# A change to a kernel

A Trainium2 kernel in Tile. Each change is traced through the code before it is run; then its result is given, and at the end why.

## The inputs

From the reference program:

~~~python
D_MODEL = 4096
BATCH = 1
SEQ = 256
DEPTH = 1
MIX_WIDTH = D_MODEL
CONV_WIDTH_CH = MIX_WIDTH // 2
ATTN_HEADS = 16
HEAD_DIM = 128
ATTN_WIDTH = ATTN_HEADS * HEAD_DIM
CONV_KERNEL = 31
DILATED_PATTERNS = ((128, 1), (512, 4), (2048, 16))
ATTN_BLOCK = 128
REL_BUCKETS = 32
REL_MAX_DISTANCE = 1024
NORM_EPS = 1e-6
LN_EPS = 1e-5
NEG_INF = -1e30
IN_SPLITS = (CONV_WIDTH_CH, CONV_WIDTH_CH, CONV_WIDTH_CH,
             ATTN_WIDTH, ATTN_WIDTH, ATTN_WIDTH, ATTN_WIDTH)
IN_WIDTH = sum(IN_SPLITS)
kernel_name = "hybrid_conformer_conv_dilated_window_attn_encoder"
_drawn_inputs = setup_inputs
def setup_inputs(seed: int = 0) -> dict:
    key = jax.random.key(seed)
    ks = jax.random.split(key, 12)
    f32 = jnp.float32
    x = jax.random.normal(ks[0], (BATCH, SEQ, D_MODEL), f32)
    norm_g = 1.0 + 0.02 * jax.random.normal(ks[1], (DEPTH, D_MODEL), f32)
    w_in = jax.random.normal(ks[2], (DEPTH, D_MODEL, IN_WIDTH), f32) * D_MODEL ** -0.5
    q_norm_g = 1.0 + 0.02 * jax.random.normal(ks[3], (DEPTH, HEAD_DIM), f32)
    k_norm_g = 1.0 + 0.02 * jax.random.normal(ks[4], (DEPTH, HEAD_DIM), f32)
    rel_bias = 0.5 * jax.random.normal(ks[5], (REL_BUCKETS, ATTN_HEADS), f32)
    conv_w = jax.random.normal(ks[6], (DEPTH, CONV_KERNEL, CONV_WIDTH_CH), f32) * CONV_KERNEL ** -0.5
    conv_b = 0.02 * jax.random.normal(ks[7], (DEPTH, CONV_WIDTH_CH), f32)
    conv_ln_g = 1.0 + 0.02 * jax.random.normal(ks[8], (DEPTH, CONV_WIDTH_CH), f32)
    conv_ln_b = 0.02 * jax.random.normal(ks[9], (DEPTH, CONV_WIDTH_CH), f32)
    w_out = jax.random.normal(ks[10], (DEPTH, MIX_WIDTH, D_MODEL), f32) * MIX_WIDTH ** -0.5
    return {"x": x, "norm_g": norm_g, "w_in": w_in, "q_norm_g": q_norm_g, "k_norm_g": k_norm_g,
            "rel_bias": rel_bias, "conv_w": conv_w, "conv_b": conv_b, "conv_ln_g": conv_ln_g,
            "conv_ln_b": conv_ln_b, "w_out": w_out}
def setup_inputs(seed=0):
    import zlib
    import numpy as np
    out = dict(_drawn_inputs(seed))
    spreads = {}
    factors = {'norm_g': 7.086,
     'q_norm_g': 8.0,
     'k_norm_g': 8.0,
     'conv_b': 5.978,
     'conv_ln_g': 8.0,
     'conv_ln_b': 8.0}
    for name, (base, spread) in spreads.items():
        noise = np.random.default_rng([zlib.crc32(name.encode()), seed]).standard_normal(out[name].shape)
        drawn = base * np.exp(spread * noise) if base else spread * noise
        out[name] = __import__('jax').numpy.asarray(drawn.astype(out[name].dtype))
    for name, factor in factors.items():
        out[name] = (out[name] * factor).astype(out[name].dtype)
    return out
~~~

## The kernel

This version passes the check below. Parts that the changes do not touch are left out, as marked.

~~~python
import math
from collections import deque
from contextlib import ExitStack
import numpy as np
import concourse.bass as bass
import concourse.tile as tile
from concourse import mybir
from concourse._compat import with_exitstack
F32 = mybir.dt.float32
F32R = mybir.dt.float32r
AF = mybir.ActivationFunctionType
ALU = mybir.AluOpType
AX = mybir.AxisListType
P = 128
S = 256
D = 4096
KT = D // P
NH = 16
DH = 128
CW = 2048
TAPS = 31
MID = TAPS // 2
NORM_EPS = 1e-6
LN_EPS = 1e-5
SCALE = DH ** -0.5
NEG = -1e30
RB = 32
NDEL = 2 * S
PRODUCT = 227
FILL, SAVED = ((0.97, 0.85), (1.0, 0.97)), (700, 1500)
RAW = 3
LANDING = 8500
QUEUED = 2000
SETTLED = 3000
CP_MIN = 900
C4 = 16
X_LOAD = {0: 12, 1: 16, 3: 20, 5: 24, 6: 28}
X_SQUARE = {4: 4, 5: 0, 6: 8, 7: 12, 8: 16, 9: 20, 10: 24, 11: 28}
N_SPLIT, N_WAIT = 10, 3
EVAC_TABLE = {"conv": AF.Sigmoid, "agv": AF.Silu, "gate": AF.Silu}
C_VAL, C_GLU, C_GATE, C_Q, C_K, C_V, C_AG = (2048 * i for i in range(7))
GROUPS = [("conv", cb, C_GLU + 512 * cb, C_VAL + 512 * cb) for cb in range(4)]
# ... lines 43 to 48 left out
N_IN = len(GROUPS)
GROUPS += [("out", og, 1024 * og, 1024 * og + 512) for og in range(4)]
FUSED_IN = range(1, 9)
SUMS = (2, 4, 6, 8, 10, 12, 13)
FUSED = [SUMS if g in FUSED_IN else () for g in range(N_IN)]
# ... lines 54 to 57 left out
ORDERS = N_IN * [range(16)]
ORDERS += [(8, 9, 10, 11, 12, 13, 14, 0, 15, 1, 4, 2, 5, 3, 6, 7)]
ORDERS += 3 * [(8, 9, 0, 10, 1, 11, 2, 12, 3, 13, 4, 14, 5, 6, 15, 7)]
W_SLOTS, W_MORE = 4, 4
VECS = {"conv_b": 0, "ln_g": 16, "ln_b": 32, "q_g": 48, "k_g": 49}
def _relative():
    bucket, pattern = np.zeros(NDEL, np.int64), np.zeros(NDEL, np.float32)
    half, exact, dmax = RB // 2, RB // 4, 1024
    for m in range(NDEL):
# ... lines 67 to 70 left out
        else:
# ... lines 72 to 75 left out
            )
            b = min(b, half - 1)
        b += half if d > 0 else 0
        bucket[m] = b
# ... lines 80 to 82 left out
NONE, ONE, TWO = ((0, 0),), ((1, 0),), ((0, 2), (1, 0))
class Lane:
    def __init__(self, width, engines=(0, 1)):
        self.gens = deque()
        self.width = width
        self.engines = engines
    def add(self, gen):
        self.gens.append(gen)
    def step(self, left, spend):
        spent = 0
        for gen in list(self.gens)[: self.width]:
            if any(left[i] <= 0 for i in self.engines):
                break
            try:
                cost = next(gen) or 0
            except StopIteration:
                self.gens.remove(gen)
                continue
            cost = cost if isinstance(cost, tuple) else (cost, 0)
            spend(*cost)
# ... lines 103 to 115 left out
):
    nc = tc.nc
    xs = x[0].rearrange("(s p) d -> p s d", p=P)
    state = {"side": "side", "taps": True, "held": 0}
    const = ctx.enter_context(tc.tile_pool(name="const", bufs=1))
    sb = ctx.enter_context(tc.tile_pool(name="sb", bufs=1))
    ps = ctx.enter_context(tc.tile_pool(name="ps", bufs=1, space=bass.MemoryType.PSUM))
    def t4(name):
        return sb.tile([P, 4, 256], F32, tag="c4", bufs=C4, name=name)
    def t2(name):
        return sb.tile([P, 512], F32, tag="t2", bufs=5, name=name)
    def h2(name):
        return t2(name).rearrange("p (a b) -> p a b", a=2)
    def side(name):
        state["held"] += 1
        return ps.tile([P, 512], F32, tag=state["side"], bufs=4, name=name)
    ones = const.tile([P, P], F32, name="ones")
    nc.vector.memset(ones, 1.0 / CW)
    def rsqrt(src, shape, mul, eps, name, wait=True):
        n = int(np.prod(shape[1:]))
        tag, bufs = ("rs_small", 6) if n <= 32 else ("rs_big", 5)
        width = [P, S + 2] if tag == "rs_big" else shape
        v, r, t = (
            sb.tile(width, F32, tag=tag, bufs=bufs, name=name + i)[:, : shape[1]] for i in "vrt"
        )
        cost = 160 + n
        nc.vector.tensor_scalar(v, src, mul, eps, op0=ALU.mult, op1=ALU.add)
        yield cost
        if wait:
            yield from settled()
        nc.scalar.activation(r, v, AF.Sqrt)
        yield 0, 1400 + n
        if wait:
            yield from settled()
        nc.vector.reciprocal(r, r)
        nc.vector.tensor_mul(t, r, r)
        yield 3 * cost
        nc.vector.tensor_mul(t, t, v)
        nc.vector.tensor_scalar(t, t, -0.5, 1.5, op0=ALU.mult, op1=ALU.add)
        nc.vector.tensor_mul(r, r, t)
        yield 3 * cost
        return r
    warm = const.tile([P, 1], F32, name="warm")
    first_x = const.tile([P, KT + S], F32, name="first_x")
    g_cols = first_x[:, 0:KT]
    vec_cols = const.tile([P, 50], F32, name="vec_cols")
    def col(nm, i=0):
        return vec_cols[:, VECS[nm] + i : VECS[nm] + i + 1]
    n_pairs = KT // 2
    groups, n_in = GROUPS, N_IN
    NG = len(groups)
    left, now = [0, 0], [0]
    def spend(dve, act=0):
        left[0] -= dve
        left[1] -= act
    def landing(more=0):
        end = now[0] + LANDING + more
        while now[0] < end:
            yield
    def settled():
        end = now[0] + SETTLED
        while now[0] < end:
            yield
    def credit(ns):
        for i in range(2):
            left[i] += FILL[state["taps"]][i] * ns
        now[0] += ns
    raw_tiles = {}
    def load_pair(j, cuts=(0, 2048), between=None):
        g, jj = divmod(j, n_pairs)
        if g >= NG:
            return
        jj = ORDERS[g][jj]
        if groups[g][0] == "out":
            jj = (jj + n_pairs // 2) % n_pairs
        rt = sb.tile([P, 2048], F32, tag="raw", bufs=RAW, name=f"raw{j}")
# ... lines 192 to 197 left out
    def new_pair(j, nm):
        return [
            sb.tile([P, 2, S], F32R, tag=f"x{part}", bufs=n_pairs, name=f"{nm}{part}{j}")
            for part in "hl"
        ]
    raw_pairs = {}
    xT = {}
    def load_xT(k0, n, queue, tile_=None, at=0):
        t = t4(f"xT{k0}") if tile_ is None else tile_
        queue.dma_start(
            t[:, at : at + n, :].rearrange("p a b -> p (a b)"),
            x_cols[:, KT + S * k0 : KT + S * (k0 + n)],
        )
        for i in range(n):
            xT[k0 + i] = t[:, at + i, :]
        return t
    x_tiles = {}
    def sum_squares():
        total = t4("squares")
        for i, k0 in enumerate(X_SQUARE.values()):
            t = t4(f"sq{k0}") if i else total
            if k0:
                nc.scalar.activation(t, x_tiles[k0], AF.Square)
            else:
                nc.scalar.activation(t[:, 0, :], xT[0], AF.Square)
                nc.scalar.activation(t[:, 1:, :], x_tiles[0][:, :3, :], AF.Square)
            spend(0, 1055)
            yield
            if i:
                nc.vector.tensor_add(total, total, t)
                spend(1225)
        total = flat(total)
# ... lines 230 to 235 left out
    def split_x(k):
        j, i = divmod(k, 2)
        if j not in raw_pairs:
            raw_pairs[j] = new_pair(j, "x")
        h, l = (t[:, i, :] for t in raw_pairs[j])
        src = xT[k]
        nc.scalar.activation(h, src, AF.Copy, scale=g_cols[:, k : k + 1])
        nc.vector.scalar_tensor_tensor(
            l, src, g_cols[:, k : k + 1], h.bitcast(F32), op0=ALU.mult, op1=ALU.subtract
        )
        xh[k], xl[k] = h, l
        spend(480, 500)
# ... lines 248 to 273 left out
    def both(j):
        k0 = 2 * j // 4 * 4
        return x_tiles[k0][:, 2 * j - k0 : 2 * j - k0 + 2, :] if k0 else None
    split_gens = deque()
    def split_more(forced=False):
        for gen in list(split_gens)[: 2 if forced else N_SPLIT]:
            if left[0] <= 0 and not forced:
                break
            cost = next(gen, None)
            if cost is None:
                split_gens.remove(gen)
            else:
                spend(*(cost if isinstance(cost, tuple) else (cost,)))
    def x_sums(j):
        yield from block_sums(
            j, src_of=xT, parts=(xnh, xnl), out=xsum, name="xs", small=j in SUMS[5:]
        )
    def block_sums(j, src_of, parts, out, name, small=False):
        a11, a21, a12, a22 = (by_block(src_of[2 * j + k])[:, s] for k in range(2) for s in range(2))
        t = t2(f"{name}_{j}")
        s1, s2, s3, s4 = (
            t[:, P * i : P * i + P].rearrange("p (a i) -> p a i", a=4) for i in range(4)
        )
        nc.vector.tensor_sub(s1, a21, a22)
        nc.vector.tensor_sub(s2, s1, a11)
        yield 580
        nc.vector.tensor_sub(s3, a11, a21)
        nc.vector.tensor_add(s4, a12, s2)
        yield 580
        if small:
            both = [sb.tile([P, 512], F32R, tag="toep", bufs=4, name=f"{name}p{j}{i}") for i in "hl"]
        else:
            both = sb.tile([P, 2, 512], F32R, tag="c4", bufs=C4, name=f"{name}p{j}")
            both = both[:, 0], both[:, 1]
        nc.scalar.copy(both[0], t)
        yield 0, 620
        nc.vector.tensor_sub(both[1], t, both[0].bitcast(F32))
        names = {f"s{i + 1}": [b[:, P * i : P * i + P] for b in both] for i in range(4)}
        names["a11"] = [m[2 * j][:, :P] for m in parts]
        names["a12"] = [m[2 * j + 1][:, :P] for m in parts]
        names["a22"] = [m[2 * j + 1][:, P:] for m in parts]
        out[j] = names
        yield 690
    def by_block(ap):
        if len(ap.shape) == 3:
            return ap.rearrange("p t (s a i) -> p (t s) a i", s=2, a=4)
        return ap.rearrange("p (s a i) -> p s a i", s=2, a=4) if len(ap.shape) == 2 else ap
    def finish_rstd(total):
        pm = side("rms")
        nc.tensor.matmul(pm[:, :S], ones, total, start=True, stop=True)
        for i in range(2):
            nc.tensor.matmul(
                pm[:, S + i : S + i + 1], total[:, P * i : P * i + P], ones[:, 0:1],
                start=True, stop=True,
            )
        yield
        steps = rsqrt(pm[:, : S + 2], [P, S + 2], CW / D, NORM_EPS, "rx", wait=False)
        cost = next(steps)
        state["held"] -= 1
        yield cost
        r = yield from steps
        state["rstd_row"] = r[:, :S]
        state["rstd"] = [r[:, S + i : S + i + 1] for i in range(2)]
    gqk = const.tile([P, 1], F32, name="gqk")
    wT = const.tile([P, 16, TAPS], F32, name="wT")
    bias_dram = tc.dram_tile([NH, NDEL], F32, name="bias_dram")
    def setup_gen():
        for _ in range(8):
            yield
        nc.sync.dma_start(vec_cols, vecs)
        nc.sync.dma_start(wT.rearrange("p a b -> p (a b)"), conv_w)
        for _ in range(4):
            yield
        nc.vector.tensor_mul(gqk, col("q_g"), col("k_g"))
        yield
        tb = t4("tb").rearrange("p a b -> p (a b)")[0:NH, :]
        nc.sync.dma_start(tb, bias_rows)
        for _ in range(4):
            yield
        nc.vector.tensor_add(tb[:, :NDEL], tb[:, :NDEL], tb[:, NDEL:])
        nc.sync.dma_start(bias_dram, tb[:, :NDEL])
        yield 600
    def woven(ap):
        return ap.rearrange("p (a b) -> p b a", a=2)
    def twice(ap):
        return bass.AP(tensor=ap.tensor, offset=ap.offset, ap=[ap.ap[0], [0, 2], *ap.ap[1:]])
    aT, cT, mixA = {}, {}, {}
    conv_ready = {}
    def to_dram(srcs, n, name):
        ds = []
        for i, src in enumerate(srcs):
            ds.append(tc.dram_tile([P, 4 * n], F32, name=f"{name}d{i}"))
            nc.gpsimd.dma_start(ds[i], src)
        return ds
    def from_dram(ds, dsts, n):
        for d, dst in zip(ds, dsts):
            for b in range(4):
                nc.gpsimd.dma_start(
                    dst[32 * b : 32 * b + 32, :].rearrange("p (a n) -> p a n", a=4),
                    bass.AP(
                        tensor=d.tensor,
                        offset=d.offset + b * n,
                        ap=[[4 * n, 32], [P * n, 4], [1, n]],
                    ),
                )
    def through_dram(srcs, dsts, n, name, more=QUEUED):
        ds = to_dram(srcs, n, name)
        yield from landing(more - QUEUED)
        from_dram(ds, dsts, n)
        yield from landing(more)
    def flat(tile_):
        return tile_.rearrange("p a b -> p (a b)")
    def turn_blocks(tiles, name):
        out = []
        for i, tile_ in enumerate(tiles):
            tmp = flat(t4(f"{name}{i}"))
            view = tmp.rearrange("p (b t s i) -> p s t b i", b=4, t=4, s=2)
            for s in range(2):
                nc.vector.transpose(
                    view[:, s],
                    flat(tile_)[:, 512 * s : 512 * s + 512].rearrange(
                        "p (t b x) -> p t b x", t=4, b=4
                    ),
                )
                yield 700
            out.append(tmp)
        return out
    def turn_far(tiles, name):
        tmps = yield from turn_blocks(tiles, name)
        yield from through_dram(tmps, [flat(t) for t in tiles], 256, name)
    def near(far, name, **scale):
        t = t4(name)
        nc.scalar.activation(
            t.rearrange("p t (s a i) -> p (t s) a i", s=2, a=4),
            flat(far).rearrange("p (a t s i) -> p (t s) a i", a=4, t=4, s=2),
            AF.Copy, **scale,
        )
        return t
    def far_view(tile_):
        return flat(tile_).rearrange("p (a t s i) -> p (t s) a i", a=4, t=4, s=2)
    def turned(tile_):
        v = far_view(tile_)
        return [v[:, 2 * t : 2 * t + 2] for t in range(4)]
    a_dram = {}
    def glu_post(cb, a):
        yield
        tmps = yield from turn_blocks([a], f"turn_a{cb}")
        a_dram[cb] = to_dram(tmps, 256, f"turn_a{cb}")
        yield from landing()
        conv_ready[cb] = True
    def fetch_gen(cb):
        while cb not in conv_ready:
            yield
        far = t4(f"far_a{cb}")
        from_dram(a_dram[cb], [flat(far)], 256)
        yield from landing()
        aT[cb] = near(far, f"a{cb}")
        yield 0, 1150
    taps, made = deque(), deque()
    cps = deque((const.tile([P, 4, S], F32, name=f"cp{i}"), 0) for i in range(2))
    def conv_range(k):
        return k - MID, max(0, MID - k), min(S, S + MID - k)
    def conv_products(cb):
        while cb not in cT:
            yield
        a = aT[cb]
        while taps and taps[-1][0] == cb:
            if not cps or cps[0][1] > now[0]:
                yield
                continue
            _, k = taps.pop()
            cp, _ = cps.popleft()
            sh, lo, hi = conv_range(k)
            for t in range(4):
                nc.scalar.activation(
                    cp[:, t, lo:hi], a[:, t, lo + sh : hi + sh], AF.Copy,
                    scale=wT[:, 4 * cb + t, k : k + 1],
                )
                if t == 3:
                    made.append((k, cp, now[0] + SETTLED))
                if t % 2:
                    yield 0, 1020
    conv = {"n": 0, "until": 0}
    def add_by_transfer():
        if state["taps"] or not made or max(made[0][2], conv["until"]) > now[0]:
            return
        k, cp, _ = made.popleft()
        _, lo, hi = conv_range(k)
        nc.gpsimd.dma_start(conv["sum"][:, :, lo:hi], cp[:, :, lo:hi], accum_op=ALU.add)
        conv["until"] = now[0] + LANDING + QUEUED
        cps.append((cp, conv["until"]))
        conv["n"] -= 1
    conv_first = {}
    def center_gen(cb):
        while cb not in aT:
# ... lines 469 to 481 left out
    def conv_gen(cb):
        while cb not in conv_first:
            yield
        a = aT[cb]
        cT[cb] = c = conv["sum"] = conv_first[cb]
        order = sorted((k for k in range(TAPS) if k != MID), key=lambda k: abs(k - MID))
        taps.extend((cb, k) for k in order)
        conv["n"] = len(order)
        while conv["n"] or conv["until"] > now[0]:
            if left[0] <= 0 or conv["until"] > now[0]:
                yield
            elif state["taps"] and made and made[0][2] <= now[0]:
                k, cp, _ = made.popleft()
                _, lo, hi = conv_range(k)
                nc.vector.tensor_add(c[:, :, lo:hi], c[:, :, lo:hi], cp[:, :, lo:hi])
                cps.append((cp, now[0] + SETTLED))
                conv["n"] -= 1
                yield 1225
            elif taps and left[0] > (0 if state["taps"] else 400):
                _, k = taps.popleft()
                sh, lo, hi = conv_range(k)
                conv["n"] -= 1
                for t in range(4):
                    nc.vector.scalar_tensor_tensor(
                        c[:, t, lo:hi], a[:, t, lo + sh : hi + sh],
                        wT[:, 4 * cb + t, k : k + 1], c[:, t, lo:hi],
                        op0=ALU.mult, op1=ALU.add,
                    )
                    yield 470
            else:
                yield
            if conv["n"] == 6 and cb < 3 and cb + 1 not in fetched:
                fetched.add(cb + 1)
                fetch_lane.add(fetch_gen(cb + 1))
        conv_done[cb] = True
    fetched = set()
    conv_done = {}
    def bcast4(ap):
        return bass.AP(tensor=ap.tensor, offset=ap.offset, ap=[ap.ap[0], [0, 4], [1, S]])
    def channel_mean(srcs, name, tot=None):
        tot = t4(name + "tot") if tot is None else tot
        for i, src in enumerate(srcs[1:]):
            nc.vector.tensor_add(tot, srcs[0] if i == 0 else tot, src)
            yield 1220
        flat = tot.rearrange("p a b -> p (a b)")
        for n in (512, 256):
            nc.vector.tensor_add(flat[:, :n], flat[:, :n], flat[:, n : 2 * n])
            yield 160 + n
        tot = flat[:, :S]
        yield from settled()
        while not state["side"]:
            yield
        pm = side(name + "pm")
        nc.tensor.matmul(pm[:, :S], ones, tot, start=True, stop=True)
        yield
        return pm
    ln_done = {}
    def ln_gen():
        while 3 not in conv_done:
            yield
        pm = yield from channel_mean([cT[cb] for cb in range(4)], "mu")
        mu = sb.tile([P, S + 2], F32, tag="rs_big", bufs=5, name="mu")[:, :S]
        nc.scalar.copy(mu, pm[:, :S])
        state["held"] -= 1
        yield 0, 400
        yield from settled()
        for cb in range(4):
            nc.vector.tensor_sub(cT[cb], cT[cb], bcast4(mu))
            yield 1220
        yield from settled()
        sq = [t4(f"sq{cb}") for cb in range(4)]
        for cb in range(4):
            while left[1] <= 0:
                yield
            nc.scalar.activation(sq[cb], cT[cb], AF.Square)
            yield 0, 1050
        yield from settled()
        pv = yield from channel_mean(sq, "va", sq[0])
        steps = rsqrt(pv[:, :S], [P, S], 1.0, LN_EPS, "rc")
        cost = next(steps)
        state["held"] -= 1
        yield cost
        r = yield from steps
        for cb in range(4):
            nc.vector.tensor_mul(cT[cb], cT[cb], bcast4(r))
            yield 1220
        yield from settled()
        for cb in range(4):
            for t in range(4):
                ch = 4 * cb + t
                while left[1] <= 0:
                    yield
                nc.scalar.activation(
                    cT[cb][:, t, :], cT[cb][:, t, :], AF.Silu,
                    bias=col("ln_b", ch), scale=col("ln_g", ch),
                )
                yield 0, 600
            ln_done[cb] = True
    mix_ready, mix_pairs = {}, {}
    g_dram = {}
    def gate_post(cb, g):
        yield
        tmps = yield from turn_blocks([g], f"turn_g{cb}")
        g_dram[cb] = to_dram(tmps, 256, f"turn_g{cb}")
    def gated_gen():
        while 3 not in conv_done:
            yield
        for cb in range(4):
            g = t4(f"far_g{cb}")
            from_dram(g_dram[cb], [flat(g)], 256)
            yield from landing()
            while cb not in ln_done:
                yield
            c = by_block(cT[cb])
            nc.vector.tensor_mul(c, c, far_view(g))
            for t in range(4):
                mix_ready[NH + 4 * cb + t] = c[:, 2 * t : 2 * t + 2]
            for j in range(2):
                mix_pairs[NH // 2 + 2 * cb + j] = c[:, 4 * j : 4 * j + 4]
            yield 1225
    def ag_post(hg, ag):
        yield
        yield from turn_far([ag], f"turn_ag{hg}")
        mixA[hg] = ag
    vt, qt, kt = {}, {}, {}
    qk_ready = {}
    def qk_norm(hg):
        st = sb.tile([P, 16], F32, tag="rs_small", bufs=6, name=f"ssqk{hg}")
        both = (qt[hg], kt[hg])
        for i, src in enumerate(both):
            v = src.rearrange("p a b -> p (a b)")
            for n in range(8):
                while left[1] <= 0:
                    yield
                junk = sb.tile([P, DH], F32, tag="junk", bufs=1, name=f"sq{hg}_{i}_{n}")
                nc.scalar.activation(
                    junk, v[:, DH * n : DH * n + DH], AF.Square,
                    accum_out=st[:, 8 * i + n : 8 * i + n + 1],
                )
                if n % 2:
                    yield 0, 980
        yield from settled()
        r = yield from rsqrt(st, [P, 16], 1.0 / DH, NORM_EPS, f"rqk{hg}")
        yield from settled()
        for i, src in enumerate(both):
            v = src.rearrange("p a b -> p (a b)")
            for n in range(8):
                while left[1] <= 0:
                    yield
                w_ = v[:, DH * n : DH * n + DH]
                nc.scalar.activation(
                    w_, w_, AF.Copy, scale=r[:, 8 * i + n : 8 * i + n + 1]
                )
                if n % 2:
                    yield 0, 800
        yield from settled()
        yield from turn_far([qt[hg], kt[hg]], f"turn_qk{hg}")
        qt[hg] = near(qt[hg], f"near_q{hg}", scale=gqk)
        yield 0, 1150
        qk_ready[hg] = True
    def head_gen(hg, hh):
        h = 4 * hg + hh
        hs = slice(DH * hh, DH * hh + DH)
        while hg not in qk_ready:
            yield
        T = sb.tile([P, 512], F32, tag="toep", bufs=4, name=f"T{h}")
        nc.sync.dma_start(
            T[:, :384],
            bass.AP(
                tensor=bias_dram.tensor,
                offset=bias_dram.offset + h * NDEL + 1,
                ap=[[1, P], [1, 384]],
            ),
        )
        yield from landing()
        while not state["side"]:
            yield
        psc = side(f"psc{h}").rearrange("p (i j) -> p i j", i=2)
        for it in range(2):
            nc.tensor.matmul(
                psc[:, it, :], qt[hg][:, hh, P * it : P * it + P], turned(kt[hg])[hh],
                start=True, stop=True,
            )
        yield
        pr = t2(f"pr{h}")
        pi = pr.rearrange("p (i j) -> p i j", i=2)
        window = bass.AP(
            tensor=T.tensor, offset=T.offset + S - 1, ap=[T.ap[0], [P, 2], [-1, 256]]
        )
        nc.vector.scalar_tensor_tensor(pi, psc, SCALE, window, op0=ALU.mult, op1=ALU.add)
        state["held"] -= 1
        nm = sb.tile([P, 2], F32, tag="st", bufs=8, name=f"nm{h}")
        z = sb.tile([P, 2], F32, tag="st", bufs=8, name=f"z{h}")
        nc.vector.reduce_max(nm, pi, axis=AX.X, negate=True)
        yield 1370
        yield from settled()
        for it in range(2):
            nc.scalar.activation(
                pi[:, it, :], pi[:, it, :], AF.Exp,
                bias=nm[:, it : it + 1], accum_out=z[:, it : it + 1],
            )
        yield 0, 1380
        yield from settled()
        nc.vector.reciprocal(z, z)
        yield 160
        yield from settled()
        for it in range(2):
            nc.scalar.activation(
                pi[:, it, :], pi[:, it, :], AF.Copy, scale=z[:, it : it + 1]
            )
        yield 0, 1000
        yield from settled()
        tmp = T
        nc.vector.transpose(
            tmp.rearrange("p (b c i) -> p c b i", b=4, c=4),
            pr.rearrange("p (c b x) -> p c b x", c=4, b=4),
        )
        yield 700
        yield from through_dram([tmp], [pr], 128, f"turn_p{h}", 3 * QUEUED)
        pT = pr.rearrange("p (a i j x) -> p j i a x", a=4, i=2, j=2)
        while hg not in mixA or not state["side"]:
            yield
        po = side(f"po{h}")
        for jt in range(2):
            nc.tensor.matmul(
                po[:, :S], vt[hg][:, jt, hs], pT[:, jt], start=jt == 0, stop=jt == 1
            )
        yield
        m = turned(mixA[hg])[hh]
        nc.vector.tensor_mul(m, m, by_block(po[:, :S]))
        state["held"] -= 1
        mix_ready[h] = m
        mix_pairs[h // 2] = far_view(mixA[hg])[:, hh // 2 * 4 : hh // 2 * 4 + 4]
        yield 415
    mh, ml = {}, {}
    progress = {"in": -1}
    mx = {}
    def mix_split_gen():
        waiting, later, done = list(ORDERS[N_IN]), [], 0
        while waiting or later:
            ready = [j for j in waiting if 2 * j in mix_ready and 2 * j + 1 in mix_ready]
            if not ready or progress["in"] < done + 3:
                if later:
                    j = later.pop(0)
                    yield from block_sums(j, src_of=mix_ready, parts=(mh, ml), out=mx, name="ms")
                else:
                    yield
                continue
            j = ready[0]
            waiting.remove(j)
            done += 2
            h, l = new_pair(j, "m")
            nc.scalar.copy(by_block(h), mix_pairs[j])
            yield 0, 620
            nc.vector.tensor_sub(by_block(l), mix_pairs[j], by_block(h).bitcast(F32))
            for i in range(2):
                mh[2 * j + i], ml[2 * j + i] = h[:, i, :], l[:, i, :]
            yield 690
            if j in FUSED[N_IN]:
                yield from block_sums(j, src_of=mix_ready, parts=(mh, ml), out=mx, name="ms")
            elif j in FUSED[-1]:
                later.append(j)
    post_lane, head_lane, gate_lane, mix_lane = Lane(2, (0,)), Lane(4), Lane(1, ()), Lane(1)
    fetch_lane, ag_lane = Lane(1, (1,)), Lane(1, ())
    conv_lane, ln_lane, cp_lane = Lane(1, ()), Lane(1, (0,)), Lane(1, (1,))
    center_lane = Lane(1, (1,))
    post_lane.add(setup_gen())
    fetch_lane.add(fetch_gen(0))
    for cb in range(4):
        conv_lane.add(conv_gen(cb))
        center_lane.add(center_gen(cb))
        cp_lane.add(conv_products(cb))
    ln_lane.add(ln_gen())
    gate_lane.add(gated_gen())
    mix_lane.add(mix_split_gen())
    lanes = (
        gate_lane, fetch_lane, center_lane, ag_lane, post_lane, head_lane, ln_lane, ln_lane, post_lane,
        mix_lane, mix_lane,
    )
    def pump(more=0):
        credit(more)
        if left[0] > 0:
            split_more()
        for lane in lanes:
            lane.step(left, spend)
        add_by_transfer()
        for _ in range(0 if split_gens else 8):
            if not conv_lane.step(left, spend):
                break
        for _ in range(2):
            if left[1] > CP_MIN and state["taps"] and not split_gens:
                cp_lane.step(left, spend)
        for i in range(2):
            left[i] = min(left[i], SAVED[i])
    def more_rows():
        if split_gens:
            split_more(True)
        else:
            pump(PRODUCT)
    def busy():
        return head_lane.gens or gate_lane.gens
    xr_tiles = {}
    def add_out(g, e, s, acc, queues=(nc.sync,)):
        c, n = groups[g][2 + e], 512 // len(queues)
        for i, queue in enumerate(queues):
            t = xr_tiles[(g, e)][:, s, n * i : n * i + n]
            nc.vector.tensor_add(t, t, acc[:, n * i : n * i + n])
            spend(690 // len(queues))
            queue.dma_start(y[0][P * s : P * s + P, c + n * i : c + n * i + n], t)
    def half_tile(g, e):
        kind, idx = groups[g][:2]
        tile_ = t4(f"{kind}{idx}_{e}")
        flat = tile_.rearrange("p a b -> p (a b)")
        return tile_, flat.rearrange("p (s c) -> p s c", s=2)
    def evacuate(g, e, accs):
        rstd = state["rstd"]
        if e == 1:
            pair, tile_ = state["sig"]
        else:
            tile_, pair = half_tile(g, e)
            state["sig"] = pair, tile_
        for s in range(2):
            t = pair[:, s, :]
            if e == 0:
                nc.scalar.activation(t, accs[s], AF.Sigmoid, scale=rstd[s])
            else:
                nc.vector.scalar_tensor_tensor(t, accs[s], rstd[s], t, op0=ALU.mult, op1=ALU.mult)
                spend(745)
        spend(0, 690)
        post(g, e, tile_, pair)
    def evacuate_sum(g, e, s, acc):
        kind = groups[g][0]
        fn = EVAC_TABLE.get(kind, AF.Copy) if e == 0 or kind == "gate" else AF.Copy
        fused = (g, e) in more_tiles
        if not fused and s == 0:
# ... lines 817 to 835 left out
    def post(g, e, tile_, pair):
        kind, idx = groups[g][:2]
        if kind == "conv" and e == 1:
            post_lane.add(glu_post(idx, tile_))
        elif kind == "gate":
            post_lane.add(gate_post(2 * idx + e, tile_))
        elif kind == "agv" and e == 0:
            ag_lane.add(ag_post(idx, tile_))
        elif kind == "agv":
            vt[idx] = pair
        elif kind == "qk" and e == 0:
            qt[idx] = tile_
        elif kind == "qk":
            kt[idx] = tile_
            post_lane.add(qk_norm(idx))
            for hh in range(4):
                head_lane.add(head_gen(idx, hh))
    more_tiles = {}
    accs = {}
    def products(n, e, part):
        g, k = divmod(n, KT)
        if k == 0 and part == 0:
            accs[(g, e)] = [
                ps.tile([P, 512], F32, tag="acc", bufs=4, name=f"acc{g}_{e}_{s}") for s in range(2)
            ]
        h, l = xh[k], xl[k]
        key = divmod(n, 2)
        wp = woven(stream.parts[key][part][:, 512 * e : 512 * e + 512])
        for s in range(2):
            a = accs[(g, e)][s]
            hs, ls = h[:, P * s : P * s + P], l[:, P * s : P * s + P]
            if part == 0:
                nc.tensor.matmul(a, hs, wp, start=k == 0, stop=False)
                nc.tensor.matmul(a, ls, wp, start=False, stop=False)
            else:
                nc.tensor.matmul(a, hs, wp, start=False, stop=k == KT - 1)
        credit(PRODUCT * (4 - 2 * part))
        if part == 1:
            if k == KT - 1:
                evacuate(g, e, accs.pop((g, e)))
            if e == 1:
                del stream.parts[key]
                stream.free(key)
    class Stream:
        def __init__(self):
            self.held = {"ws": 0, "c4": 0}
            self.tags = {}
            self.more = 0
# ... lines 884 to 893 left out
        def room(self, n, more):
            held = self.held
            return held["ws"] + n <= W_SLOTS and held["c4"] + more <= self.more
        def tile(self, name, of, tag):
            self.held[tag] += 1
            self.tags.setdefault(of, []).append(tag)
            bufs, n = (W_SLOTS, 2048) if tag == "ws" else (C4, 1024)
            return sb.tile([P, n], F32R, tag=tag, bufs=bufs, name=name)
        def two(self, name, of):
            if self.room(0, 2):
                return [self.tile(f"{name}{i}", of, "c4") for i in range(2)]
            t = self.tile(name, of, "ws")
            return t[:, :1024], t[:, 1024:]
        def free(self, of):
            for tag in self.tags.pop(of):
                self.held[tag] -= 1
        def step(self):
            if not self.todo or not any(self.room(*need) for need in self.todo[0][0]):
                return False
            _, f, u = self.todo.popleft()
            f()
            self.parts_left[u] -= 1
            if not self.parts_left[u]:
                del raw_tiles[u]
                load_pair(u + RAW)
            return True
        def split_one(self, u):
            def part(k):
                src = raw_tiles[u][:, k]
                h, l = self.two(f"wh{u}_{k}", (u, k))
                nc.scalar.copy(h, src)
                nc.vector.tensor_sub(l, src, h.bitcast(F32))
                spend(1225, 1055)
                self.parts[(u, k)] = (h, l)
            def first():
                src = raw_tiles[0][:, 0]
                h, l = self.two("wh0_0", (0, 0))
                a, b = slice(0, 512), slice(512, 1024)
                nc.vector.tensor_copy(h[:, a], src[:, a])
                split_x(0)
                nc.scalar.copy(h[:, b], src[:, b])
                for c in (a, b):
                    nc.vector.tensor_sub(l[:, c], src[:, c], h[:, c].bitcast(F32))
                self.parts[(0, 0)] = (h, l)
            return [(TWO, first if u + k == 0 else lambda k=k: part(k)) for k in range(2)]
        def split_plain(self, u):
            def first():
                self.parts[(u, "h")] = self.tile(f"wh{u}", (u, "h"), "ws")
                high(0)
            def high(k):
                h = self.parts[(u, "h")][:, 1024 * k : 1024 * k + 1024]
                nc.scalar.copy(h, raw_tiles[u][:, k])
                spend(0, 1055)
            def low():
                h, l = self.parts[(u, "h")], self.tile(f"wl{u}", (u, "l"), "ws")
                src = raw_tiles[u].rearrange("p k c -> p (k c)")
                nc.vector.tensor_sub(l, src, h.bitcast(F32))
                spend(2290)
                self.parts[(u, "l")] = l
            return [(ONE, first), (NONE, lambda: high(1)), (ONE, low)]
        def split_fused(self, u):
            def blocks():
                return raw_tiles[u].rearrange("p k (e c) -> p (k e) c", e=2)
            def both(name, src, names):
                hl = self.two(f"{name}_{u}", (u, name))
                h, l = (t.rearrange("p (a c) -> p a c", a=2) for t in hl)
                nc.scalar.copy(h, src)
                nc.vector.tensor_sub(l, src, h.bitcast(F32))
                spend(1225, 1055)
                for i, nm in enumerate(names):
                    self.parts[(u, nm)] = (h[:, i, :], l[:, i, :])
            def one():
                r = blocks()
                both("b", r[:, 0:2, :], ("b11", "b21"))
                nc.vector.tensor_add(r[:, 0:4:3, :], r[:, 0:3:2, :], twice(r[:, 3, :]))
                spend(1225)
            def two():
                r = blocks()
                t = self.tile(f"b22_{u}", (u, "b22"), "c4" if self.room(0, 1) else "ws")
# ... lines 973 to 982 left out
            def three():
                both("t13", blocks()[:, 0:4:3, :], ("t1", "t3"))
            def four():
                both("t42", blocks()[:, 1:3, :], ("t4", "t2"))
            return [(TWO, one), (((0, 1), (1, 0)), two), (TWO, three), (TWO, four)]
        def bank(self, g, name, tag):
            return ps.tile([P, 512], F32, tag=tag, bufs=4, name=f"{name}_{g}")
        def triple(self, acc, a, b, start, stop):
            h, l = (woven(part) for part in b)
            nc.tensor.matmul(acc, a[0], h, start=start, stop=False)
            nc.tensor.matmul(acc, a[1], h, start=False, stop=False)
            nc.tensor.matmul(acc, a[0], l, start=False, stop=stop)
            credit(3 * PRODUCT)
        def add(self):
            return next(self.adding, None)
        def before(self):
            while self.step():
                pass
# ... lines 1001 to 1095 left out
        def blocks_of(self, u, j, rows, part):
            w = self.parts[(u, part)]
            for k in range(2):
                a = [rows[i][2 * j + k] for i in range(2)]
                yield (
                    [[t[:, P * s : P * s + P] for t in a] for s in range(2)],
                    [
                        woven(w[:, 1024 * k + 512 * e : 1024 * k + 512 * e + 512])
                        for e in range(2)
                    ],
                )
# ... lines 1107 to 1124 left out
        def plain_last(self, u, j, rows, s, e, one):
            acc = one[f"c{s + 1}{e + 1}"]
            for part in "hl":
                for k, (a, b) in enumerate(self.blocks_of(u, j, rows, part)):
                    end = part == "l" and k == 1
                    nc.tensor.matmul(acc, a[s][0], b[e], start=False, stop=end)
                    if part == "h":
                        nc.tensor.matmul(acc, a[s][1], b[e], start=False, stop=False)
            credit(6 * PRODUCT)
# ... lines 1134 to 1231 left out
    mix_lane.engines = ()
    for g in range(n_in, NG):
        stream.group(g)
def _layout(i):
    def cols(a):
        return a.reshape(-1, P).T
# ... lines 1238 to 1253 left out
    return {
# ... lines 1255 to 1259 left out
        "bias_rows": np.concatenate(
            [i["rel_bias"].T[:, bucket], np.tile(pattern, (NH, 1))], axis=1
        ),
    }
_OUT = ((1, S, D), "float32")
def kernel(**inputs):
# ... lines 1266 to 1270 left out
    for name, a in feed.items():
        a = np.ascontiguousarray(a)
        arrays[f"in_{name}_dram"] = a
        args.append(
            nc.dram_tensor(
# ... lines 1276 to 1278 left out
    args.append(
        nc.dram_tensor(
# ... lines 1281 to 1288 left out
~~~

## The check

Each version is built for the chip and then run in the instruction-level simulator with its race detector on. The run must end, and the outputs must be finite and agree with the reference within bounds. A version can fail by a data race, a semaphore race, a deadlock, NaN or inf, wrong values, a read of memory that it has not written, or a refusal by the build. The simulator fills memory that was never written with NaN and refuses most reads of bytes that still belong to an earlier tile. Tile gives a tile its slot at its first write; tiles of one tag take their slots in the order in which the code first writes them, while other ready work may be reordered; a deadlock over slots is found when the kernel is built.

## Change 1, to the kernel above

~~~diff
--- before.py
+++ after.py
@@ -176,6 +176,9 @@
         end = now[0] + SETTLED
         while now[0] < end:
             yield
+    def engine(i):
+        while left[i] <= 0:
+            yield
     def credit(ns):
         for i in range(2):
             left[i] += FILL[state["taps"]][i] * ns
@@ -344,7 +347,9 @@
         nc.sync.dma_start(wT.rearrange("p a b -> p (a b)"), conv_w)
         for _ in range(4):
             yield
-        nc.vector.tensor_mul(gqk, col("q_g"), col("k_g"))
+        nc.vector.scalar_tensor_tensor(
+            gqk, col("q_g"), SCALE, col("k_g"), op0=ALU.mult, op1=ALU.mult
+        )
         yield
         tb = t4("tb").rearrange("p a b -> p (a b)")[0:NH, :]
         nc.sync.dma_start(tb, bias_rows)
@@ -402,7 +407,7 @@
         tmps = yield from turn_blocks(tiles, name)
         yield from through_dram(tmps, [flat(t) for t in tiles], 256, name)
     def near(far, name, **scale):
-        t = t4(name)
+        t = sb.tile([P, 4, 256], scale.pop("dtype", F32), tag="c4", bufs=C4, name=name)
         nc.scalar.activation(
             t.rearrange("p t (s a i) -> p (t s) a i", s=2, a=4),
             flat(far).rearrange("p (a t s i) -> p (t s) a i", a=4, t=4, s=2),
@@ -533,7 +538,7 @@
             yield
         pm = side(name + "pm")
         nc.tensor.matmul(pm[:, :S], ones, tot, start=True, stop=True)
-        yield
+        yield from settled()
         return pm
     ln_done = {}
     def ln_gen():
@@ -604,6 +609,7 @@
         yield from turn_far([ag], f"turn_ag{hg}")
         mixA[hg] = ag
     vt, qt, kt = {}, {}, {}
+    qh, ql, kh, kl, vh, vl = {}, {}, {}, {}, {}, {}
     qk_ready = {}
     def qk_norm(hg):
         st = sb.tile([P, 16], F32, tag="rs_small", bufs=6, name=f"ssqk{hg}")
@@ -636,9 +642,29 @@
                     yield 0, 800
         yield from settled()
         yield from turn_far([qt[hg], kt[hg]], f"turn_qk{hg}")
-        qt[hg] = near(qt[hg], f"near_q{hg}", scale=gqk)
-        yield 0, 1150
+        kh[hg] = near(kt[hg], f"kh{hg}", dtype=F32R)
+        nc.vector.tensor_scalar(flat(qt[hg]), flat(qt[hg]), gqk, None, op0=ALU.mult)
+        yield 690, 1150
+        yield from settled()
+        qh[hg] = near(qt[hg], f"qh{hg}", dtype=F32R)
+        kl[hg] = sb.tile([P, 4, 256], F32R, tag="c4", bufs=C4, name=f"kl{hg}")
+        nc.vector.tensor_sub(by_block(kl[hg]), far_view(kt[hg]), by_block(kh[hg]).bitcast(F32))
+        yield 1225, 1150
+        yield from settled()
+        ql[hg] = sb.tile([P, 4, 256], F32R, tag="c4", bufs=C4, name=f"ql{hg}")
+        nc.vector.tensor_sub(by_block(ql[hg]), far_view(qt[hg]), by_block(qh[hg]).bitcast(F32))
+        yield 1225
         qk_ready[hg] = True
+    def split_v(hg):
+        yield
+        h = sb.tile([P, 2, 512], F32R, tag="c4", bufs=C4, name=f"vh{hg}")
+        nc.scalar.copy(h, vt[hg])
+        yield 0, 1055
+        yield from settled()
+        vl[hg] = vt[hg].bitcast(F32R)
+        nc.vector.tensor_sub(vl[hg], vt[hg], h.bitcast(F32))
+        vh[hg] = h
+        yield 1225
     def head_gen(hg, hh):
         h = 4 * hg + hh
         hs = slice(DH * hh, DH * hh + DH)
@@ -658,39 +684,50 @@
             yield
         psc = side(f"psc{h}").rearrange("p (i j) -> p i j", i=2)
         for it in range(2):
-            nc.tensor.matmul(
-                psc[:, it, :], qt[hg][:, hh, P * it : P * it + P], turned(kt[hg])[hh],
-                start=True, stop=True,
-            )
+            a = [q[hg][:, hh, P * it : P * it + P] for q in (qh, ql)]
+            b = [woven(k[hg][:, hh, :]) for k in (kh, kl)]
+            nc.tensor.matmul(psc[:, it, :], a[0], b[0], start=True, stop=False)
+            nc.tensor.matmul(psc[:, it, :], a[1], b[0], start=False, stop=False)
+            nc.tensor.matmul(psc[:, it, :], a[0], b[1], start=False, stop=True)
         yield
+        yield from engine(0)
         pr = t2(f"pr{h}")
         pi = pr.rearrange("p (i j) -> p i j", i=2)
-        window = bass.AP(
-            tensor=T.tensor, offset=T.offset + S - 1, ap=[T.ap[0], [P, 2], [-1, 256]]
-        )
-        nc.vector.scalar_tensor_tensor(pi, psc, SCALE, window, op0=ALU.mult, op1=ALU.add)
-        state["held"] -= 1
         nm = sb.tile([P, 2], F32, tag="st", bufs=8, name=f"nm{h}")
         z = sb.tile([P, 2], F32, tag="st", bufs=8, name=f"z{h}")
-        nc.vector.reduce_max(nm, pi, axis=AX.X, negate=True)
-        yield 1370
-        yield from settled()
+        for it in range(2):
+            nc.vector.tensor_tensor_reduce(
+                pi[:, it, :].rearrange("p (s t) -> p t s", s=2),
+                psc[:, it, :].rearrange("p (t s) -> p t s", s=2),
+                bass.AP(
+                    tensor=T.tensor, offset=T.offset + S - 1 + P * it,
+                    ap=[T.ap[0], [-1, P], [-P, 2]],
+                ),
+                -1.0, 3e38, ALU.add, ALU.min, nm[:, it : it + 1],
+            )
+        state["held"] -= 1
+        yield 960
+        yield from settled()
+        yield from engine(1)
         for it in range(2):
             nc.scalar.activation(
                 pi[:, it, :], pi[:, it, :], AF.Exp,
-                bias=nm[:, it : it + 1], accum_out=z[:, it : it + 1],
+                bias=nm[:, it : it + 1], scale=-1.0, accum_out=z[:, it : it + 1],
             )
         yield 0, 1380
         yield from settled()
+        yield from engine(0)
         nc.vector.reciprocal(z, z)
         yield 160
         yield from settled()
+        yield from engine(1)
         for it in range(2):
             nc.scalar.activation(
                 pi[:, it, :], pi[:, it, :], AF.Copy, scale=z[:, it : it + 1]
             )
         yield 0, 1000
         yield from settled()
+        yield from engine(0)
         tmp = T
         nc.vector.transpose(
             tmp.rearrange("p (b c i) -> p c b i", b=4, c=4),
@@ -698,17 +735,27 @@
         )
         yield 700
         yield from through_dram([tmp], [pr], 128, f"turn_p{h}", 3 * QUEUED)
-        pT = pr.rearrange("p (a i j x) -> p j i a x", a=4, i=2, j=2)
-        while hg not in mixA or not state["side"]:
+        ph, pl = T.bitcast(F32R), pr.bitcast(F32R)
+        yield from engine(1)
+        nc.scalar.copy(ph, pr)
+        yield 0, 620
+        yield from settled()
+        yield from engine(0)
+        nc.vector.tensor_sub(pl, pr, ph.bitcast(F32))
+        yield 690
+        while hg not in mixA or hg not in vh or not state["side"]:
             yield
         po = side(f"po{h}")
         for jt in range(2):
-            nc.tensor.matmul(
-                po[:, :S], vt[hg][:, jt, hs], pT[:, jt], start=jt == 0, stop=jt == 1
-            )
+            a = [v[hg][:, jt, hs] for v in (vh, vl)]
+            b = [p.rearrange("p (a i j x) -> p j a x i", a=4, i=2, j=2)[:, jt] for p in (ph, pl)]
+            nc.tensor.matmul(po[:, :S], a[0], b[0], start=jt == 0, stop=False)
+            nc.tensor.matmul(po[:, :S], a[1], b[0], start=False, stop=False)
+            nc.tensor.matmul(po[:, :S], a[0], b[1], start=False, stop=jt == 1)
         yield
+        yield from engine(0)
         m = turned(mixA[hg])[hh]
-        nc.vector.tensor_mul(m, m, by_block(po[:, :S]))
+        nc.vector.tensor_mul(m, m, po[:, :S].rearrange("p (a x i) -> p i a x", a=4, i=2))
         state["held"] -= 1
         mix_ready[h] = m
         mix_pairs[h // 2] = far_view(mixA[hg])[:, hh // 2 * 4 : hh // 2 * 4 + 4]
@@ -741,10 +788,10 @@
                 yield from block_sums(j, src_of=mix_ready, parts=(mh, ml), out=mx, name="ms")
             elif j in FUSED[-1]:
                 later.append(j)
-    post_lane, head_lane, gate_lane, mix_lane = Lane(2, (0,)), Lane(4), Lane(1, ()), Lane(1)
+    post_lane, head_lane, gate_lane, mix_lane = Lane(2, (0,)), Lane(4, ()), Lane(1, ()), Lane(1)
     fetch_lane, ag_lane = Lane(1, (1,)), Lane(1, ())
     conv_lane, ln_lane, cp_lane = Lane(1, ()), Lane(1, (0,)), Lane(1, (1,))
-    center_lane = Lane(1, (1,))
+    center_lane, v_lane = Lane(1, (1,)), Lane(1, ())
     post_lane.add(setup_gen())
     fetch_lane.add(fetch_gen(0))
     for cb in range(4):
@@ -755,7 +802,7 @@
     gate_lane.add(gated_gen())
     mix_lane.add(mix_split_gen())
     lanes = (
-        gate_lane, fetch_lane, center_lane, ag_lane, post_lane, head_lane, ln_lane, ln_lane, post_lane,
+        gate_lane, fetch_lane, center_lane, ag_lane, v_lane, post_lane, head_lane, *4 * (ln_lane,), post_lane,
         mix_lane, mix_lane,
     )
     def pump(more=0):
@@ -843,6 +890,7 @@
             ag_lane.add(ag_post(idx, tile_))
         elif kind == "agv":
             vt[idx] = pair
+            v_lane.add(split_v(idx))
         elif kind == "qk" and e == 0:
             qt[idx] = tile_
         elif kind == "qk":
~~~

### Trace

1. Hunks in order:
   - `engine(i)`: a generator that yields until `left[i] > 0`.
   - `setup_gen`: `gqk` gains the factor `SCALE`.
   - `near`: takes a `dtype`; tag `c4`.
   - `channel_mean`: a longer pause after its matmul.
   - `qk_norm`: `kh`, `qh`, `kl`, `ql` replace `near_q`, all tag `c4`.
   - `split_v`: new `vh` in `c4`; `vl` lies over `vt`.
   - `head_gen`: split score matmuls, `tensor_tensor_reduce`, Exp with `scale=-1.0`, `ph`/`pl` over `T`/`pr`, a new `po` column order.
   - Lanes: `head_lane` ungated, `v_lane` new, `ln_lane` stepped four times.
   - `post`: adds `split_v(idx)` when agv, e=1, arrives.

2. Scale. Before, scores were `SCALE * (q·gqk·k) + window`. Now `gqk` = q_g·SCALE·k_g, and `nc.vector.tensor_scalar(flat(qt[hg]), flat(qt[hg]), gqk, None, op0=ALU.mult)` multiplies q by it. After `turn_far` the partition is the head dimension, and `gqk` is `[P, 1]` by head dimension, so the axis agrees. `gqk` is written in `setup_gen` under the same name. SCALE enters once: the later instruction uses -1.0.

3. `near`: `scale.pop("dtype", F32)` runs before `**scale` is expanded, so `activation` never sees `dtype`. The caller `near(far, f"a{cb}")` still gets F32. `kh` writes natural order (t, s, a, i) from the far order (a, t, s, i).

4. Are the residuals aligned with the high parts? `by_block(kl)` is `p (t s) a i`, with t stride 256 and s stride 128, which merge. `far_view(kt)` is also `(t s) a i`, with strides 64 and 32, which merge too. `by_block(kh).bitcast(F32)` matches. All have shape [128, 8, 4, 32]. `ql` uses the scaled `qt`, and so does `qh`, traced after the scaling. Tile tracks the in-place write of `qt` against both readers. Closed.

5. Score columns. `woven(k[hg][:, hh, :])` maps key 128·a + b to column 2b + a. The input is `psc[:, it, :]` as `(t s) -> t s`: column 2t+s is key 128s+t. The output `pi` as `(s t) -> t s` puts it at 128s+t. The window is at offset S-1+128·it with steps [-1, 128], [-128, 2].
   - t=0, s=0, it=0: 255; the old pattern gave 255 for key 0.
   - t=5, s=1, it=0: 255-5-128 = 122; the old one gave 255-133 = 122.
   - t=127, s=1, it=1: 383-255 = 128; the old one gave 128.
   - The greatest index is 383, inside the 384 loaded columns.

6. The reduction. Read with its arguments as scale -1.0, start 3e38, add, then min, it gives `pi` = -(qk + bias) and `nm` = min(`pi`) = -max. Exp takes -1·pi + nm = logit - max, at most 0. A masked entry becomes +1e30, below 3e38, and its exp is 0. Nothing becomes inf, since every row has its diagonal key. Operands: `psc` is the only PSUM tensor and the window is SBUF, so the rule of the Trainium skill (page PSUM — Partial Sum Buffer) of at most one PSUM tensor input on VectorE holds.

7. Accumulation flags. For each `it`: start True, then False, then False with stop. The two `it` regions share one bank, and the second start clears the whole bank's bits, as the same page states. By then the first group has finished in issue order, and that page has matmuls complete in program order. Its data are kept. For `po`, `start=jt == 0` is on one matmul only, five follow without it, and the last stops. Output [128, 256] is the same region each time. Sound.

8. P·V columns. `p (a i j x) -> p j a x i` at `jt` has shape [128, 4, 32, 2], 256 columns, column 64a+2x+i. `po[:, :S].rearrange("p (a x i) -> p i a x", a=4, i=2)` restores (i, a, x), the order that `turned(mixA)` holds as (s, a, i). Both halves `ph` and `pl` use the same view. Column 0 is a=0, x=0, i=0; the last, 255, is a=3, x=31, i=1.

9. Reused bytes. `ph` lies over `T`. `T` was written by `transpose` into all 512 columns, then read by `to_dram`. The copy into `ph` comes after `from_dram` has filled `pr` in four blocks of 32 partitions. Could the copy overwrite `T` while the DMA still reads it? Both accesses are to one tile, so Tile orders the write behind the read. `pl` in place of `pr` reads and writes the same elements, and the read of `pr` by the copy is ordered before it. `vl` over `vt` is the same pattern; `vt` has no other reader now. All matmul operands are written through F32R outputs: `vh`, `vl`, `ph`, `pl`, `kh`, `kl`, `qh`, `ql`.

10. Names before use. Heads wait for `qk_ready[hg]`, set after all four splits, and for `hg not in vh`, where `vh` is set after `vl`. `v_lane` is in `lanes`, so `split_v` runs.

11. Does a generator spin? `engine` needs `left` to rise, through `credit`. `Lane(4)` formerly stopped at `left[i] <= 0` as well, so the dependence on credit is older than the change, and `settled` needs `now` from the same function. `more_rows` credits `PRODUCT` once `split_gens` is empty. Callers that wait on `held` are among the left-out lines of `group`/`fused`.

12. Slots. Tag `c4` has 16. Per head group the passing code held `near_q`, `kt`, `vt`, `mixA` during the heads: 4. Now `qh`, `ql`, `kh`, `kl`, `vh`, `vt`, `mixA`: 7, with `kt` dying after `kl` and `qt` after `ql`. Others are `cT` up to 4, `aT`, five non-small sums (until the fused input groups end), and up to `self.more` stream tiles. Is there a cycle? A `c4` tile waiting for a slot blocks later `c4` tiles, but the heads that free the seven use `toep`, `t2`, `st` and `side`, plus the already written `mixA`; after `qk_ready` and `vh` they write no new `c4` tile. So heads can drain while a later tile waits, as far as their instructions do not stand behind the waiting write on its engine, unless their `toep` slots are held by the two small sums (four tiles, all four slots) while the fused groups need `c4`. The order of `GROUPS` and the setting of `self.more` are left out, so this cannot be totalled. No printed line closes a cycle.

13. Weighing. Layouts, signs, flags and byte reuse agree at every printed line. The riskiest new access is `tensor_tensor_reduce` over the woven scores, closed by the index check in step 5. The remaining doubt is `c4` pressure ending in a slot deadlock at the build, which the printed lines do not show. The forecast is a pass.

Verdict before the run: it passes the check (chance of passing: 66 in 100).

### Result

The version deadlocked.

~~~text
DeadlockException: Deadlock detected!
Tile raw213_9009 (needed by I-9010, InstDMACopy from kernel.py::197) is waiting for a slot of tag 'raw' of pool 'sb' (bufs=3); all of that tag's slots are held by raw210_8885, raw211_8917, raw212_8969.
Tile kl3_8994 (needed by I-8995, InstTensorTensor from kernel.py::651) is waiting for a slot of tag 'c4' of pool 'sb' (bufs=16); all of that tag's slots are held by agv0_0_5787, agv1_0_7409, agv2_0_8925, agv2_1_8940, cT0_1472, cT1_4334, cT2_6344, cT3_7512, far_g0_8675, kh3_8951, qh3_8992, qk3_0_8161, qk3_1_8177, sq0_8954, sq1_8955, vh2_8980.
If the tiles on a line above must be live at the same time, raise bufs= for their tag or give some of them another tag.
  line 1332, in kernel: with tile.TileContext(nc) as tc, tc.manual_schedule():
~~~

## Trying a fix

Step 12 left this `c4` total open. The 16 holders are `cT0` to `cT3`, `far_g0`, three mix tiles, `agv2_1`, `vh2`, `sq0`, `sq1` and four of group 3; `kl3` is the seventeenth, `ql3`, `sq2` and `sq3` follow. The `raw` line is likely a consequence. The repair must lower the live count.

~~~diff
--- before.py
+++ after.py
@@ -545,5 +545,6 @@
         while 3 not in conv_done:
             yield
-        pm = yield from channel_mean([cT[cb] for cb in range(4)], "mu")
+        sq = [cp for cp, _ in cps]
+        pm = yield from channel_mean([cT[cb] for cb in range(4)], "mu", sq[0])
         mu = sb.tile([P, S + 2], F32, tag="rs_big", bufs=5, name="mu")[:, :S]
         nc.scalar.copy(mu, pm[:, :S])
@@ -555,12 +556,14 @@
             yield 1220
         yield from settled()
-        sq = [t4(f"sq{cb}") for cb in range(4)]
         for cb in range(4):
             while left[1] <= 0:
                 yield
-            nc.scalar.activation(sq[cb], cT[cb], AF.Square)
+            nc.scalar.activation(sq[min(cb, 1)], cT[cb], AF.Square)
             yield 0, 1050
-        yield from settled()
-        pv = yield from channel_mean(sq, "va", sq[0])
+            if cb:
+                yield from settled()
+                nc.vector.tensor_add(sq[0], sq[0], sq[1])
+                yield 1220
+        pv = yield from channel_mean(sq[:1], "va", sq[0])
         steps = rsqrt(pv[:, :S], [P, S], 1.0, LN_EPS, "rc")
         cost = next(steps)
@@ -643,16 +646,17 @@
         yield from settled()
         yield from turn_far([qt[hg], kt[hg]], f"turn_qk{hg}")
-        kh[hg] = near(kt[hg], f"kh{hg}", dtype=F32R)
-        nc.vector.tensor_scalar(flat(qt[hg]), flat(qt[hg]), gqk, None, op0=ALU.mult)
-        yield 690, 1150
-        yield from settled()
-        qh[hg] = near(qt[hg], f"qh{hg}", dtype=F32R)
-        kl[hg] = sb.tile([P, 4, 256], F32R, tag="c4", bufs=C4, name=f"kl{hg}")
-        nc.vector.tensor_sub(by_block(kl[hg]), far_view(kt[hg]), by_block(kh[hg]).bitcast(F32))
-        yield 1225, 1150
-        yield from settled()
-        ql[hg] = sb.tile([P, 4, 256], F32R, tag="c4", bufs=C4, name=f"ql{hg}")
-        nc.vector.tensor_sub(by_block(ql[hg]), far_view(qt[hg]), by_block(qh[hg]).bitcast(F32))
-        yield 1225
+        qt[hg] = near(qt[hg], f"near_q{hg}", scale=gqk)
+        yield 0, 1150
+        kt[hg] = near(kt[hg], f"near_k{hg}")
+        yield 0, 1150
+        yield from settled()
+        for src, high, low, nm in ((qt, qh, ql, "q"), (kt, kh, kl, "k")):
+            high[hg] = sb.tile([P, 4, 256], F32R, tag="c4", bufs=C4, name=f"{nm}h{hg}")
+            nc.scalar.copy(high[hg], src[hg])
+            yield 0, 1055
+            yield from settled()
+            low[hg] = src[hg].bitcast(F32R)
+            nc.vector.tensor_sub(low[hg], src[hg], high[hg].bitcast(F32))
+            yield 1225
         qk_ready[hg] = True
     def split_v(hg):
~~~

The two `cp` tiles are idle once `conv_done[3]` is set, so the squares and the mean total leave `c4`. Residuals laid over the reordered q and k cap each group at four tiles instead of six. The listed moment then needs 14 of 16, with no new SBUF. The doubt is a later peak with `agv3`, a gate group, the mix sums or the unprinted stream share, and the numbers of the split products, which no run has yet shown. Chance of passing: 60 in 100.

The patched version was refused by the build.

~~~text
DOES NOT COMPILE: [INTERNAL_ERROR] [NCC_INLA001] Unhandled exception with message: === BIR verification failed ===
Reason: Instruction output is consumed by FP32r matmult I-6457 but is not rounded to FP32r
Instruction: I-6170
Opcode: Activation
Instruction Source: (Activation: I-6170)Source Kernel "kernel:"File "kernel.py",line 411
Output index: 0
Argument AP:
Access Pattern: [[1024,128],[1,1024]]
Offset: 0
Memory Location: {near_q0_6169}@SB<0,67552>(128x4096)#Internal DebugInfo: <near_q0_6169||[128, 4, 256]>
[cut]
~~~

### A second try, on top of the first

The `c4` deadlock is gone, but the first patch fell short: the build refuses `near_q0`, written by `nc.scalar.activation` in `near` as F32 and read through `src[hg].bitcast(F32R)` by an FP32r matmul. The later `tensor_sub` rounds every element, yet the earlier unrounded write to that tile still counts. The change has the same slip: `vl` over `vt`, `ph` over `T` and `pl` over `pr`, each with F32 writers. Each operand needs its own F32R tile. Splitting k before q holds five `c4` tiles at most. `ph` can follow `T` in `toep`, but `pl` is written while `pr` lives: four heads, one such overlap and one `block_sums` tile make six `t2` slots. Moving `mu` and the `rc` trio into the idle second `cp` leaves `rs_big` only the `rx` trio, which pays for it.

~~~diff
--- before.py
+++ after.py
@@ -124,5 +124,5 @@
         return sb.tile([P, 4, 256], F32, tag="c4", bufs=C4, name=name)
     def t2(name):
-        return sb.tile([P, 512], F32, tag="t2", bufs=5, name=name)
+        return sb.tile([P, 512], F32, tag="t2", bufs=6, name=name)
     def h2(name):
         return t2(name).rearrange("p (a b) -> p a b", a=2)
@@ -132,9 +132,9 @@
     ones = const.tile([P, P], F32, name="ones")
     nc.vector.memset(ones, 1.0 / CW)
-    def rsqrt(src, shape, mul, eps, name, wait=True):
+    def rsqrt(src, shape, mul, eps, name, wait=True, tiles=None):
         n = int(np.prod(shape[1:]))
-        tag, bufs = ("rs_small", 6) if n <= 32 else ("rs_big", 5)
+        tag, bufs = ("rs_small", 6) if n <= 32 else ("rs_big", 3)
         width = [P, S + 2] if tag == "rs_big" else shape
-        v, r, t = (
+        v, r, t = tiles or (
             sb.tile(width, F32, tag=tag, bufs=bufs, name=name + i)[:, : shape[1]] for i in "vrt"
         )
@@ -547,5 +547,5 @@
         sq = [cp for cp, _ in cps]
         pm = yield from channel_mean([cT[cb] for cb in range(4)], "mu", sq[0])
-        mu = sb.tile([P, S + 2], F32, tag="rs_big", bufs=5, name="mu")[:, :S]
+        mu = sq[1][:, 3, :]
         nc.scalar.copy(mu, pm[:, :S])
         state["held"] -= 1
@@ -566,5 +566,7 @@
                 yield 1220
         pv = yield from channel_mean(sq[:1], "va", sq[0])
-        steps = rsqrt(pv[:, :S], [P, S], 1.0, LN_EPS, "rc")
+        steps = rsqrt(
+            pv[:, :S], [P, S], 1.0, LN_EPS, "rc", tiles=[sq[1][:, i, :] for i in range(3)]
+        )
         cost = next(steps)
         state["held"] -= 1
@@ -646,16 +648,14 @@
         yield from settled()
         yield from turn_far([qt[hg], kt[hg]], f"turn_qk{hg}")
-        qt[hg] = near(qt[hg], f"near_q{hg}", scale=gqk)
-        yield 0, 1150
-        kt[hg] = near(kt[hg], f"near_k{hg}")
-        yield 0, 1150
-        yield from settled()
-        for src, high, low, nm in ((qt, qh, ql, "q"), (kt, kh, kl, "k")):
-            high[hg] = sb.tile([P, 4, 256], F32R, tag="c4", bufs=C4, name=f"{nm}h{hg}")
-            nc.scalar.copy(high[hg], src[hg])
-            yield 0, 1055
+        nc.vector.tensor_scalar(flat(qt[hg]), flat(qt[hg]), gqk, None, op0=ALU.mult)
+        yield 690
+        for src, high, low, nm in ((kt, kh, kl, "k"), (qt, qh, ql, "q")):
+            high[hg] = near(src[hg], f"{nm}h{hg}", dtype=F32R)
+            yield 0, 1150
             yield from settled()
-            low[hg] = src[hg].bitcast(F32R)
-            nc.vector.tensor_sub(low[hg], src[hg], high[hg].bitcast(F32))
+            low[hg] = sb.tile([P, 4, 256], F32R, tag="c4", bufs=C4, name=f"{nm}l{hg}")
+            nc.vector.tensor_sub(
+                by_block(low[hg]), far_view(src[hg]), by_block(high[hg]).bitcast(F32)
+            )
             yield 1225
         qk_ready[hg] = True
@@ -666,5 +666,5 @@
         yield 0, 1055
         yield from settled()
-        vl[hg] = vt[hg].bitcast(F32R)
+        vl[hg] = sb.tile([P, 2, 512], F32R, tag="c4", bufs=C4, name=f"vl{hg}")
         nc.vector.tensor_sub(vl[hg], vt[hg], h.bitcast(F32))
         vh[hg] = h
@@ -740,10 +740,11 @@
         yield 700
         yield from through_dram([tmp], [pr], 128, f"turn_p{h}", 3 * QUEUED)
-        ph, pl = T.bitcast(F32R), pr.bitcast(F32R)
         yield from engine(1)
+        ph = sb.tile([P, 512], F32R, tag="toep", bufs=4, name=f"ph{h}")
         nc.scalar.copy(ph, pr)
         yield 0, 620
         yield from settled()
         yield from engine(0)
+        pl = sb.tile([P, 512], F32R, tag="t2", bufs=6, name=f"pl{h}")
         nc.vector.tensor_sub(pl, pr, ph.bitcast(F32))
         yield 690
~~~

Every new FP32r operand now has a tile of its own whose only writers round to F32R, so the refusal has no printed cause left. Space is kept: `t2` gains 2048 bytes per partition and `rs_big` gives up two tiles of at least 1032. The listed `c4` moment counts 4 + 1 + 3 + 2 + 5 = 15, or 16 while `vt` lives. The margin is thin where group 3's v meets its scores, and the split products' numbers are still unproved. Chance of passing: 60 in 100.

The patched version passed the check.

The run confirms the two patches together: no slot deadlock, no build refusal, values within bounds; the patched version was not run on a chip. It cures both faults and keeps the split products. No run tested the F32R tiles of `vl`, `ph` and `pl` or the `rs_big` moves alone. "The repair must lower the live count" is too strong: the message also offers more `bufs=`. The first try's "instead of six" counts one too many: the last reader of `kt` is the subtraction into `kl`, so its slot can serve `ql`, and the order of change 1 also needed five. Given up: from the third on, each square waits for the addition that reads `sq[1]`. Filling `far_g0` after `ln_done` would leave one more slot free at the listed moment; no run tried it.

## Why change 1 failed

For the first fault the rule comes from the message and the slot order stated with the check: a first write waits until a holder of its tag is released, and here holders waited for work behind that write. `sq = [t4(f"sq{cb}") for cb in range(4)]` is filled before any addition, so the sum on which the release of `far_g0` and the `cT` tiles depends needs two more slots. With the former code the same set counts 14, with `near_q3` in place of `qh3` and without `kh3` and `vh2`; `sq2` and `sq3` bring it to exactly 16. That protected these lines.

The second fault's rule comes from the build's refusal: a tile read by an FP32r matmul may have no unrounded `Activation` write, even one that a rounding write later covers. The former attention matmuls read F32 tiles, so the rule did not touch them. That change 1 itself would have been refused is inferred: its build stopped earlier at the deadlock, and the refusal of the first patch names only `near_q0`.

On a chip. The build stops while the instructions are being ordered, so no program exists and nothing reaches a chip.

The trace in hindsight. Step 12 went wrong. It named the `c4` tag and the rule that a waiting tile blocks later ones, then closed with "No printed line closes a cycle". It tested only whether heads "can drain", although the blocked tile belongs to `qk_norm`, before `qk_ready`.

Its list left out the four `sq` tiles and `far_g0`, and it counted `mixA` for one head group where three were held together. It also said that the heads free all seven tiles, but `mixA` is read again by `mix_split_gen` after its heads are done. In `gated_gen`, `g = t4(f"far_g{cb}")` and its fill come before `while cb not in ln_done`. That line and the list of squares in `ln_gen` show holders that release only after further `c4` writes.

Counting the tiles held inside `qk_norm` after `turn_far` would also have shown the growth: formerly `qk3_0`, `qk3_1`, `near_q3`; now those two with `kh3`, `qh3`, `kl3`, and `vh2` besides. Against 16 slots already full with four squares, that gives 19. Step 13 kept the doubt but ranked it below a pass.

Step 9 checked that each matmul operand has an F32R output, and did not ask which F32 writes the same tile had taken before. `vl`, `ph` and `pl` shared that property; the first patch gave it to `ql` and `kl` too, and the refusal named the tile under `ql`. The patched version gives each operand its own tile.

To carry over. When a change adds tiles to a tag whose slots are shared by several interleaved generators, count the peak over all of them at once, and list each holder that is released only after another first write of that same tag. Before saving a slot by laying a rounded matmul operand over an older tile, list every write that tile has taken.
